# A change to a kernel

A Trainium2 kernel in raw Bass. Each change is traced through the code before it is run; then its result is given, and at the end why.

## The inputs

From the reference program:

~~~python
D_MODEL = 2048
BATCH = 1
SEQ = 256
DEPTH = 2
HEAD_DIM = 128
MIX_WIDTH = 2048
Q_BLOCK = 128
ROPE_THETA = 10000.0
EPS = 1e-6
MASKED = -1e30
FORCED = 1e9
NSA_HEADS = 8
NSA_KV_GROUPS = 2
NSA_CMP_LEN = 32
NSA_CMP_STRIDE = 16
NSA_CMP_HIDDEN = 256
NSA_SEL_LEN = 64
NSA_SEL_TOPN = 16
NSA_WINDOW = 512
DIFF_HEADS = 4
DIFF_QK_DIM = 64
DIFF_V_DIM = 128
DSA_HEADS = 12
DSA_KV_HEADS = 4
IDX_HEADS = 16
IDX_DIM = 64
DSA_TOPK_MAX = 256
MEM_HEADS = 4
MEM_LEN = 256
EVEN_SPLITS = (
    NSA_HEADS * HEAD_DIM,
    6 * NSA_KV_GROUPS * HEAD_DIM,
    NSA_HEADS * 3,
    NSA_HEADS * HEAD_DIM,
    DIFF_HEADS * 2 * DIFF_QK_DIM,
    DIFF_HEADS * 2 * DIFF_QK_DIM,
    DIFF_HEADS * DIFF_V_DIM,
    DIFF_HEADS * DIFF_V_DIM,
    MEM_HEADS * HEAD_DIM,
    MEM_HEADS * HEAD_DIM,
)
EVEN_IN = sum(EVEN_SPLITS)
ODD_IN = sum(ODD_SPLITS)
DEPTH_2 = 1
POOL_WIDTH = 1024
POOL_WINDOWS = (2, 4, 8, 16)
POOL_GROUPS = len(POOL_WINDOWS)
POOL_GROUP = POOL_WIDTH // POOL_GROUPS
def setup_inputs(seed=0):
    out = dict(first_inputs(seed))
    for name, value in second_inputs(seed + 1).items():
        if name != "x":
            out[name + "_2"] = value
    return out
def setup_inputs(seed=0):
    import zlib
    import numpy as np
    out = dict(_drawn_inputs(seed))
    spreads = {}
    factors = {'norm_gain': 3.049,
     'mem_norm_gain': 8.0,
     'mem_qk_gain': 8.0,
     'nsa_qk_gain': 8.0,
     'diff_qk_gain': 5.539,
     'diff_lambda': 7.103,
     'diff_subln_gain': 6.381,
     'dsa_qk_gain': 8.0,
     'g_mix_2': 4.806,
     'g_cross_2': 8.0,
     'g_mem_2': 8.0,
     'g_ffn_2': 64.0,
     'g_final_2': 7.839}
    for name, (base, spread) in spreads.items():
        noise = np.random.default_rng([zlib.crc32(name.encode()), seed]).standard_normal(out[name].shape)
        drawn = base * np.exp(spread * noise) if base else spread * noise
        out[name] = __import__('jax').numpy.asarray(drawn.astype(out[name].dtype))
    for name, factor in factors.items():
        out[name] = (out[name] * factor).astype(out[name].dtype)
    return out
~~~

## The kernel

This version passes the check below. Parts that the changes do not touch are left out, as marked.

~~~python
import math
from contextlib import ExitStack
import concourse.bass as bass
from concourse import mybir
import numpy as np
F32 = mybir.dt.float32
F32R = mybir.dt.float32r
BF16 = mybir.dt.bfloat16
I32 = mybir.dt.int32
U32 = mybir.dt.uint32
ALU = mybir.AluOpType
ACT = mybir.ActivationFunctionType
AX = mybir.AxisListType.X
P = 128
D = 2048
S = 256
NT = S // P
KC = D // P
# ... lines 19 to 31 left out
def tables():
# ... lines 33 to 67 left out
    out["iota"] = np.tile(np.arange(P, dtype=f)[None], (P, 1))
# ... lines 69 to 74 left out
def build(nc, A, out, stop=None, dbg=None):
    with ExitStack() as ctx:
        _build(nc, A, out, ctx, stop, dbg)
def _build(nc, A, out, ctx, stop, dbg):
    def sb(name, shape, dt=F32):
        return ctx.enter_context(nc.sbuf_tensor(name, shape, dt))
    def sem(name):
        return ctx.enter_context(nc.semaphore(name))
    ps = ctx.enter_context(nc.psum_tensor("ps", [P, 8, 512], F32))
# ... lines 84 to 90 left out
    work = sb("work", [P, WORK])
# ... lines 92 to 97 left out
    def W(off, *shape):
        n = int(np.prod(shape))
        assert off + n <= WORK, (off, shape)
        v = work[:, off:off + n]
        if len(shape) == 2:
            v = v.rearrange("p (a b) -> p a b", a=shape[0])
        elif len(shape) == 3:
            v = v.rearrange("p (a b c) -> p a b c", a=shape[0], b=shape[1])
        return v
    landed = [sem(f"landed{s}") for s in range(RAW)]
    hi_done = sem("hi_done")
    lo_done = sem("lo_done")
    item_used = sem("item_used")
    group_done = sem("group_done")
    evac_act = sem("evac_act")
    evac_dve = sem("evac_dve")
    norm_sum = sem("norm_sum")
    norm_var = sem("norm_var")
    norm_sd = sem("norm_sd")
    norm_r = sem("norm_r")
    over = sem("over")
    act_step = sem("act_step")
    dve_step = sem("dve_step")
    sq_ready = sem("sq_ready")
    sq_free = sem("sq_free")
    turn_ready = sem("turn_ready")
    turn_act = sem("turn_act")
    turn_dve = sem("turn_dve")
    s_ready = sem("s_ready")
    m_ready = sem("m_ready")
    p_ready = sem("p_ready")
    a_ready = sem("a_ready")
    t_ready = sem("t_ready")
    pt_ready = sem("pt_ready")
    o_ready = sem("o_ready")
    o_used = sem("o_used")
    rel_ready = sem("rel_ready")
    relu_done = sem("relu_done")
    rel_used = sem("rel_used")
    const_in = sem("const_in")
    mem_in = sem("mem_in")
    late_in = sem("late_in")
    moved = sem("moved")
    x_in = sem("x_in")
    fin_in = sem("fin_in")
    fin_sum = sem("fin_sum")
    fin_var = sem("fin_var")
    fin_sd = sem("fin_sd")
# ... lines 146 to 151 stand in the diff
    gate_ready = sem("gate_ready")
    gate_used = sem("gate_used")
    c_hi_done = sem("c_hi_done")
    c_lo_done = sem("c_lo_done")
    c_used = sem("c_used")
    kv_out = sem("kv_out")
    out_done = sem("out_done")
    items = []
    evacs = [(0, 0)]
    class Gemm:
        def __init__(self, w, c0, c1, dst, step=COLS):
            self.step = step
            self.first = len(items) // 4
            self.dst = dst
            self.widths = []
            self.act0, self.dve0 = evacs[-1]
            self.adds = dst is None
            for c in range(c0, c1, step):
                n = min(step, c1 - c)
                self.widths.append(n)
                evacs.append((evacs[-1][0] + (not self.adds), evacs[-1][1] + 1))
                for j in range(4):
                    at = 4 * KC // 4 * P * c + j * P * 4 * n
                    items.append(Item(w[at:at + P * 4 * n].rearrange("(p x) -> p x", p=P), (4, n)))
    Y = W(0, NT, D)
    M_PROJ = Y[:, :, 0:1024]
    MK, MV = [W(11520, 4, S), W(15520, 4, S)], [W(12544, NT, 512), W(16544, NT, 512)]
    MQT = [W(15616, 4, S), W(14496, 4, S)]
    MKV, MKV1 = W(4096, NT, 512), W(5120, NT, 512)
    MV1, MK1 = W(13568, NT, 512), W(14592, 4, S)
    B_PROJ = W(4096, NT, 2048)
    BQT, BKT = W(8192, 8, S), W(10240, 4, S)
    A_PROJ = W(4096, NT, 3608)
    AQT, AKT = W(11312, 8, S), W(13360, 8, S)
    SCR = 17728
    SQ, TA, TB_ = SCR, SCR + 768, SCR + 1536
    TAB = SCR + 2304
    C_PROJ = W(4096, NT, 5200)
    CQT, CKT = W(14496, 12, S), None
    IQT, IKZ = W(14496, 8, S), W(16544, 2, S)
    def cols(t, a, b):
        return t[:, :, a:b]
    def part(name, k):
        return A[f"{name}.{k}"]
    g_memkv = [None, None]
# ... lines 197 to 205 left out
    for j in range(2):
        for q in range(4):
            items.append(Item(A["cmp_w1"][j, q], (8, CMP_HID)))
# ... lines 209 to 228 left out
    for j in range(4):
        items.append(Item(A["w_co_2"][j], (4, 512)))
    pq_first = len(items) // 4
    pq_act0, pq_dve0 = evacs[-1]
    evacs.append((evacs[-1][0] + 4, evacs[-1][1] + 4))
    for g in range(4):
        for j in range(4):
            items.append(Item(A["w_pq_2"][g, j], (4, 512)))
# ... lines 237 to 247 left out
    class Turn:
        def __init__(self, blocks, split=False, dve_only=False):
            self.first, self.blocks, self.split = len(turn_counts) - 1, blocks, split
            for b, (_, outs) in enumerate(blocks):
# ... lines 252 to 255 left out
                elif (self.first + b) % 2 == 0 and not dve_only:
# ... lines 257 to 280 left out
    PTB = W(SCR + 1024, 2, 4, P)
# ... lines 282 to 294 left out
    plan = {}
# ... lines 296 to 394 left out
    IOTA = W(20704, P)
# ... lines 396 to 403 left out
    PQT = W(0, KC, S)
    SKT = W(4096, 2, P)
    SC = W(8192, NT, 16, P)
    V16 = W(12288, NT, 16, 16)
# ... lines 408 to 411 left out
    OTHER = 18432
    PICK = W(8192, 8, 256)
    KEYS = W(16128, NT, 3, P)
    SKN = W(16896, 2, P)
    MXK = W(16896, NT, 8)
    I16U = W(17152, NT * 16, 16).bitcast(U32)
    CI16U = W(17664, 3, NT * 8, 16).bitcast(U32)
    plan["sk"] = Turn([([SKN[:, j] for j in range(2)], [(SKT, (0, P), (0, 2 * P), None)])])
# ... lines 420 to 441 left out
    def stop_items():
        return {"L0": 4 * g_m[1].first, "L1": 4 * g_in2.first, "L2": 4 * g_xk.first, "L3": 4 * pq_first}[stop] + 2
    @block.sync
    def _(sp):
        for t in range(NT):
            sp.dma_start(Y[:, t], A["mem"][t * P:(t + 1) * P]).then_inc(mem_in, 16)
        for n in range(n_static if stop is None else stop_items()):
# ... lines 449 to 453 left out
            if n == RAW - 1:
                for t in range(NT):
                    sp.dma_start(x[:, t], A["x"][0, t * P:(t + 1) * P]).then_inc(x_in, 16)
        if stop is not None:
            return
        uu = A["w_u_t"]
        vv = A["w_v_2"][0].rearrange("(r c) d -> c r d", c=E1)
# ... lines 461 to 470 left out
    class Steps:
# ... lines 472 to 478 left out
        def meet(self):
            self.arrive()
            self.wait_all()
# ... lines 482 to 495 left out
        def side(self, program, n):
            if program is not None:
                self.slot = n - self.base
                next(program, None)
        def rest(self, program):
            self.slot = 10 ** 6
            for _ in program:
                pass
    @block.tensor
    def _(pe):
        st = Steps(pe, None)
        def gemm(g, side=None):
            n_full = sum(w == g.step for w in g.widths)
            def group(i, q, width):
                par = (g.first + q) % 2
                for j in range(4):
                    pe.wait_ge(lo_done, 4 * i + (4 * g.first + j + 1))
                    n = 4 * g.first + j
                    for k in range(4):
                        c = 4 * j + k
                        for t in range(NT):
# ... lines 517 to 522 left out
                            mm = pe.matmul(o, lo, wh, start=False, stop=(c == KC - 1))
                    mm.then_inc(item_used, 1)
                    if side is not None:
                        st.side(side, 4 * (g.first + i) + j)
            def emptied(i):
                if not isinstance(i, int) or g.dve0 + i - 1 > 0:
                    if not g.adds:
                        pe.wait_ge(evac_act, i + (g.act0 - 1))
                    pe.wait_ge(evac_dve, i + (g.dve0 - 1))
# ... lines 532 to 546 left out
        def turn(T):
            for _ in turn_steps(T):
                pass
        def turn_steps(T):
            for b, (srcs, outs) in enumerate(T.blocks):
# ... lines 552 to 558 left out
                for i, s in enumerate(srcs):
                    rows, w = s.shape[0], s.shape[-1]
                    mm = pe.transpose(ps[0:w, 4 + n % 4, i * P:i * P + rows], s, ident[0:rows, 0:rows])
                mm.then_inc(turn_ready, 1)
                if b % 2 == 1:
                    yield
        def scores(n):
# ... lines 566 to 569 left out
            for i in range(2):
                o = ps[:, 4 + n % 2, i * w:(i + 1) * w]
                if u["mask"] is not None:
                    pe.matmul(o, identb[:], u["mask"][:, u["tile"], 0:w], start=(i == 0), stop=False,
                              skip_group_check=True)
                    mm = pe.matmul(o, u["q"][i], u["k"][i][:, 0:w], start=False, stop=True, skip_group_check=True)
                else:
                    mm = pe.matmul(o, u["q"][i], u["k"][i][:, 0:w], start=(i == 0), stop=True,
                                   skip_group_check=True)
            mm.then_inc(s_ready, 1)
        reworked = [0]
        def attend(T):
            for _ in attend_steps(T):
                pass
        def attend_steps(T):
# ... lines 585 to 588 left out
            for r in range(N + 1):
                n = T.first + r
                if r + 1 < N:
                    scores(n + 1)
                if r < N:
                    u = units[n]
                    if u["kind"] in ("diff", "dilated"):
                        reworked[0] += 1
                        pe.wait_ge(a_ready, reworked[0])
                    else:
                        pe.wait_ge(p_ready, n + 1)
                    pt = 6 if T.aside else 6 + n % 2
                    if n >= (1 if T.aside else 2):
                        pe.wait_ge(pt_ready, n if T.aside else n - 1)
                    m = 0
                    for i in range(len(u["v"])):
                        for c in range(u["nk"]):
                            mm = pe.transpose(ps[:, pt, m * P:(m + 1) * P],
                                              PB[:, n % 2, i, c * P:(c + 1) * P], ident[:])
                            m += 1
                    mm.then_inc(t_ready, 1)
                if r >= 1:
                    n -= 1
                    u = units[n]
                    pe.wait_ge(pt_ready, n + 1)
                    if n >= (1 if T.aside else 2):
                        pe.wait_ge(o_used, n if T.aside else n - 1)
                    for i in range(len(u["v"])):
                        o = ps[:, 7 if T.aside else n % 2, i * P:(i + 1) * P]
                        for c in range(u["nk"]):
                            mm = pe.matmul(o, PTB[:, n % 2, i * u["nk"] + c], u["v"][i](c),
                                           start=(c == 0), stop=(c == u["nk"] - 1))
                    mm.then_inc(o_ready, 1)
                yield
        def layer_head(name_x, gm):
            turn(plan[name_x])
            st.meet()
            gemm(gm)
            st.meet()
        def memory_side(l):
            yield
            yield from st.meet_at(AT_MEM_ROOTS)
            yield from st.meet_at(AT_MEM_HEADS)
            yield from st.meet_at(AT_MEM_TURN)
            yield from turn_steps(plan[f"mq{l}"])
            yield from st.meet_at(AT_MEM)
            yield from attend_steps(plan[f"am{l}"])
        def norm_phases():
# ... lines 637 to 643 stand in the diff
                for q in range(4):
                    n = 4 * cmp_first + 4 * j + q
                    pe.wait_ge(lo_done, n + 1)
                    for l in range(8):
                        o = ps[:, j, 0:CMP_HID]
                        a = j * 1024 + (8 * q + l) * 32
                        hi, lo = blk_hi[:, a:a + P], blk_lo[:, a:a + P]
                        wh = w_hi[:, n % 2, l * CMP_HID:(l + 1) * CMP_HID]
                        wl = w_lo[:, n % 2, l * CMP_HID:(l + 1) * CMP_HID]
                        first, last = q + l == 0, q == 3 and l == 7
                        pe.matmul(o, hi, wh, start=first, stop=False)
                        pe.matmul(o, hi, wl, start=False, stop=False)
                        mm = pe.matmul(o, lo, wh, start=False, stop=last)
                    mm.then_inc(item_used, 1)
        def nsa_side():
            yield from st.meet_at(AT_A_SQUARES)
            yield from st.until(AT_A_ROOTS - 1)
            yield from st.meet_at(AT_A_ROOTS)
            yield from st.meet_at(AT_A_HEADS)
        def index_side():
            yield from memory_side(1)
            yield from st.until(AT_ROPE - 1)
            yield from st.meet_at(AT_ROPE)
            yield from st.until(AT_TURN - 1)
            yield from st.meet_at(AT_TURN)
            yield from turn_steps(plan["iq"])
            yield from turn_steps(plan["ik"])
            yield from st.meet_at(AT_SCORES)
            for v in range(16):
                t, b = v // 8, v % 8
                if v >= 2:
                    pe.wait_ge(relu_done, v - 1)
                for i in range(2):
                    mm = pe.matmul(ps[:, 4 + v % 2, i * S:(i + 1) * S], IQT[:, b, t * P:(t + 1) * P], IKZ[:, i],
                                   start=(i == 0), stop=True, skip_group_check=True)
                mm.then_inc(rel_ready, 1)
                if v % 2 == 1:
                    yield
            yield from st.until(AT_SQUARES - 1)
            yield from st.meet_at(AT_SQUARES)
            yield from st.until(AT_ROOTS - 1)
            yield from st.meet_at(AT_ROOTS)
            yield from st.meet_at(AT_HEADS)
        st.meet()
        turn(plan["mem0"])
# ... lines 689 to 794 left out
        st.meet()
        turn(plan["dq"])
        turn(plan["dk"])
        st.meet()
        attend(plan["ad"])
        st.meet()
        turn(plan["y2"])
        st.meet()
        gemm(g_out2)
        st.meet()
        if stop == "L2":
            return
        st.meet()
        turn(plan["mem2"])
        st.meet()
        gemm(g_xk)
        gemm(g_xv)
        st.meet()
        turn(plan["xk"])
        turn(plan["x3"])
        st.meet()
        gemm(g_xq)
        st.meet()
        turn(plan["xq"])
        st.meet()
        attend(plan["ax"])
        st.meet()
        turn(plan["y3"])
        st.meet()
        for j in range(4):
            n = 4 * co_first + j
            pe.wait_ge(lo_done, n + 1)
            for t in range(NT):
                o = ps[:, 2 * (j % 2) + t, :]
                if j >= 2 and t == 0:
                    pe.wait_ge(evac_dve, co_dve0 + j - 1)
                for k in range(4):
                    hi, lo = hT_hi[:, k, t * P:(t + 1) * P], hT_lo[:, k, t * P:(t + 1) * P]
                    wh, wl = w_hi[:, n % 2, k * 512:(k + 1) * 512], w_lo[:, n % 2, k * 512:(k + 1) * 512]
                    pe.matmul(o, hi, wh, start=(k == 0), stop=False)
                    pe.matmul(o, hi, wl, start=False, stop=False)
                    mm = pe.matmul(o, lo, wh, start=False, stop=(k == 3))
            mm.then_inc(item_used, 1)
        st.meet()
        if stop == "L3":
# ... lines 840 to 846 stand in the diff
                pe.wait_ge(evac_dve, pq_dve0 + g - 1)
            for j in range(4):
                n = 4 * (pq_first + g) + j
                pe.wait_ge(lo_done, n + 1)
                for k in range(4):
                    for c in range(4):
                        o = ps[:, 2 * (g % 2) + c // 2, (c % 2) * S:(c % 2 + 1) * S]
                        a = k * 512 + c * P
                        first = j + k == 0 and c % 2 == 0
                        last = j == 3 and k == 3
                        kc = 4 * j + k
                        pe.matmul(o, w_hi[:, n % 2, a:a + P], hT_hi[:, kc], start=first, stop=False,
                                  skip_group_check=True)
                        pe.matmul(o, w_hi[:, n % 2, a:a + P], hT_lo[:, kc], start=False, stop=False,
                                  skip_group_check=True)
# ... lines 862 to 875 stand in the diff
            pe.wait_ge(gelu_done, 4 * i + (q * QTR + s + 1))
            o = ps[:, s % 2, 0:S]
            for k in range(KC):
                wh, wl = w_hi[:, s % 2, k * P:(k + 1) * P], w_lo[:, s % 2, k * P:(k + 1) * P]
                pe.matmul(o, wh, hT_hi[:, k], start=(k == 0), stop=False)
                pe.matmul(o, wh, hT_lo[:, k], start=False, stop=False)
                mm = pe.matmul(o, wl, hT_hi[:, k], start=False, stop=(k == KC - 1))
            mm.then_inc(item_used, 1)
        def dense(i, s, g):
            n = g * STEPS + s + 1
            b = s % 2
            pe.wait_ge(hot_ready, 4 * i + n)
            pe.wait_ge(gate_used, 4 * i + n)
            for k in range(TG):
                o = ps[:, 2 + b, k * QTR:(k + 1) * QTR]
                for n in range(3):
                    mm = pe.matmul(o, hot_r[:, b, k], hot_g[:, b, n, k], start=n == 0, stop=n == 2)
            mm.then_inc(gate_ready, 1)
        def outputs(i, s, q, first, last):
            pe.wait_ge(lo_done, 4 * i + (v_first[q] + s + 1))
            pe.wait_ge(c_lo_done, 4 * i + (q * QTR + s + 1))
            for k in range(KC):
                o = ps[:, k // 2, (k % 2) * S:(k % 2 + 1) * S]
                wh, wl = w_hi[:, s % 2, k * P:(k + 1) * P], w_lo[:, s % 2, k * P:(k + 1) * P]
                new = first and k % 2 == 0 and (q == 0 or k < 8)
                pe.matmul(o, wh, c_hi[:, s % 2], start=new, stop=False, skip_group_check=True)
                pe.matmul(o, wh, c_lo[:, s % 2], start=False, stop=False, skip_group_check=True)
                mm = pe.matmul(o, wl, c_hi[:, s % 2], start=False,
                               stop=last and (q == PARTS - 1 or k < 8), skip_group_check=True)
            mm.then_inc(item_used, 1)
        LOOPS = QTR // RAW
        with pe.Fori(0, LOOPS) as i:
            for s in range(RAW):
                activations(i, s, 0)
        st.meet()
        st.meet()
        st.meet()
        turn(plan["keys"])
        pe.drain().then_inc(gate_ready, 2)
        st.meet()
        with pe.Fori(0, LOOPS) as i:
            for s in range(RAW):
                activations(i, s, 1)
                dense(i, s, 0)
        st.meet()
        for q in range(PARTS):
# ... lines 922 to 936 left out
            elif q + 1 < PARTS:
# ... lines 938 to 974 left out
    def _(act):
        st = Steps(act, act_step)
# ... lines 977 to 979 left out
        def load(dst, src):
            act.dma_start(dst, src).then_inc(late_in, 16)
            late[0] += 16
        def loaded():
            act.wait_ge(late_in, late[0])
        def split(q, s, size):
# ... lines 986 to 988 left out
            act.activation(w_hi[:, s % 2, 0:size], raw[:, s, 0:size], ACT.Copy).then_inc(hi_done, 1)
        def ahead(n):
            n += 2
            split(n // 4, n % 4, items[n].size if n < n_static else 2048)
        def gemm(g, side=None):
            def evac(i):
# ... lines 995 to 1000 left out
                act.activation(dst, ps[:, 2 * par, 0:w], ACT.Copy, scale=sm(NR)).then_inc(evac_act, 1)
            for i in range(len(g.widths)):
                for j in range(4):
                    ahead(4 * (g.first + i) + j)
# ... lines 1005 to 1009 left out
        def turn(T):
            for _ in turn_steps(T):
                pass
        def turn_steps(T):
            for b, (srcs, outs) in enumerate(T.blocks):
                n = T.first + b
                if T.split:
                    act.wait_ge(turn_ready, n + 1)
                    for hi, lo, (c0, c1), gain in outs:
                        act.activation(hi, ps[:, 4 + n % 4, c0:c1], ACT.Copy,
                                       scale=1.0 if gain is None else gain).then_inc(turn_act, 1)
                elif n % 2 == 0:
                    act.wait_ge(turn_ready, n + 1)
                    for dst, (r0, r1), (c0, c1), scale in outs:
# ... lines 1024 to 1026 left out
                        act.activation(dst, src, ACT.Copy, scale=scale or 1.0).then_inc(turn_act, 1)
                if b % 2 == 1:
                    yield
        def attend(T):
            for _ in attend_steps(T):
                pass
        def attend_steps(T):
            N = len(T.units)
            for r in range(N + 1):
# ... lines 1036 to 1046 left out
                if r >= 1:
# ... lines 1048 to 1054 left out
                    act.activation(PTB[:, n % 2, 0:m], ps[:, pt, 0:m * P].rearrange("p (m q) -> p m q", m=m),
                                   ACT.Copy).then_inc(pt_ready, 1)
                yield
        def rows_in(src):
            for t in range(NT):
                load(Y[:, t], src[t * P:(t + 1) * P])
            loaded()
# ... lines 1062 to 1079 left out
        def squares(jobs):
            for j, (src, n, dh, *_, where) in enumerate(jobs):
# ... lines 1082 to 1091 left out
        def qk(jobs, tables=(), mid=None, end=None):
            for _ in squares(jobs):
                pass
            loaded()
            st.meet()
            for dst, src in tables:
                load(dst, src)
# ... lines 1099 to 1102 left out
            loaded()
# ... lines 1104 to 1109 left out
        def gain_rows(pairs):
            for slot, ap in pairs:
                load(gsm[:, slot, 0:ap.shape[-1]], ap.partition_broadcast(P))
        def layer_head(name_x, gm):
# ... lines 1114 to 1117 left out
            loaded()
# ... lines 1119 to 1130 left out
        def nsa_side():
            yield from st.meet_at(AT_A_SQUARES)
            yield from squares(J_a)
            loaded()
# ... lines 1135 to 1139 left out
        def index_side():
            yield from memory_side(1)
            yield from st.until(AT_ROPE - 1)
            loaded()
# ... lines 1144 to 1158 left out
            load(ROPE_IN, A["rope128"])
            yield from squares(J_c)
            loaded()
# ... lines 1162 to 1166 left out
        load(ident[:], A["ident"])
        load(gains[:], A["gains"])
        gain_rows([(3, A["mem_qk_gain"][0, 0]), (1, A["mem_qk_gain"][0, 1]), (2, A["mem_qk_gain"][1, 1])])
        loaded()
        act.wait_ge(mem_in, 32)
        st.meet()
        act.dma_start(W(SCR, NT, S), A["causal"]).then_inc(const_in, 16)
        act.dma_start(W(SCR + 1024, P), A["ident"]).then_inc(const_in, 16)
# ... lines 1175 to 1189 left out
        gain_rows([(0, A["diff_qk_gain"][0, 0]), (1, A["diff_qk_gain"][0, 1]), (2, A["diff_subln_gain"][0])])
        load(LAM.rearrange("p a b -> p (a b)"), A["diff_lambda"][0].rearrange("a b -> (a b)").partition_broadcast(P))
# ... lines 1192 to 1196 left out
        qk(J_b, tables=[(ROPE64, A["rope64"])],
# ... lines 1198 to 1205 left out
        gain_rows([(j, A["nsa_qk_gain"][0, j]) for j in range(4)])
        load(PET, A["pe_t"])
        load(W2, A["cmp_w2"])
        load(ROPE_C, A["rope_cmp"])
        load(VIS, A["cmp_vis"])
        load(ROPE_A, A["rope128"])
# ... lines 1212 to 1215 left out
        loaded()
# ... lines 1217 to 1220 left out
        for n in range(4 * cmp_first, 4 * cmp_first + 8):
            ahead(n)
# ... lines 1223 to 1230 left out
        def place_values():
            for g in range(2):
                for r in range(4):
                    load(VBD[64 * g + 16 * r:64 * g + 16 * r + N_CMP, r * P:(r + 1) * P], VCR[0:N_CMP, g])
# ... lines 1235 to 1255 left out
        load(MK[1], mk_kept)
        load(MV[1], mv_kept)
# ... lines 1258 to 1262 left out
        gain_rows([(3, A["mem_qk_gain"][1, 0])])
        layer_head("x1", g_m[1])
        gain_rows([(0, A["dsa_qk_gain"][0, 0]), (1, A["dsa_qk_gain"][0, 1])])
        load(ROPE64_IN, A["rope64"])
# ... lines 1267 to 1289 left out
        load(WPOOL.rearrange("p (g c) e -> p g c e", g=4), A["w_pool_2"][0].rearrange("g (c p) e -> p g c e", p=P))
        load(POOLM, A["pool"].rearrange("p s g t -> p (s g) t"))
        load(sm(176, 8), A["pool_scale_2"])
        act.dma_start(posi[:], A["positions_2"]).then_inc(late_in, 16)
        late[0] += 16
        load(inv2[:], A["inv2"])
        gemm(g_in2)
        loaded()
        st.meet()
        st.meet()
        act.activation(ANG_CS, ANG_R, ACT.Sin)
        st.meet()
        for b in range(2):
            act.activation(MIXT[:, 2 * b:2 * b + 2], ps[:, b, :].rearrange("p (a t) -> p a t", a=2), ACT.Copy)
        load(COUNT, A["dil_count"])
        load(W(16896, NT, S), A["dil_mask"])
        loaded()
        st.meet()
        st.meet()
        for c in range(8):
            act.activation(hT_hi[:, c], ps[:, c // 2, (c % 2) * S:(c % 2 + 1) * S], ACT.Copy,
                           scale=sm(176 + c)).then_inc(mix_hi, 1)
        st.meet()
        turn(plan["dq"])
        turn(plan["dk"])
        st.meet()
        attend(plan["ad"])
        st.meet()
        turn(plan["y2"])
        st.meet()
        gemm(g_out2)
        st.meet()
        if stop == "L2":
            return finish(act, x)
        rows_in(A["mem_2"])
        turn(plan["mem2"])
        factors(Y)
        st.meet()
        gemm(g_xk)
        gemm(g_xv)
        st.meet()
        turn(plan["xk"])
        turn(plan["x3"])
        factors(x)
        st.meet()
        gemm(g_xq)
        st.meet()
        turn(plan["xq"])
        st.meet()
        attend(plan["ax"])
# ... lines 1340 to 1375 stand in the diff
            act.wait_ge(item_used, 4 * i + (u_first[q] + s + 1))
            act.activation(CTS[q % 2][:, bass.ds(4 * i + s, 1)].rearrange("p a t -> p (a t)"), ps[:, s % 2, 0:S],
                           ACT.Gelu_apprx_tanh).then_inc(gelu_done, 1)
        def u_split(i, s, q):
            split(i + (u_first[q] // 4 + (s + 2) // 4), (s + 2) % 4, 2048)
        def u_part(q):
            with act.Fori(0, LOOPS) as i:
                for s in range(RAW):
                    u_split(i, s, q)
                    activate(i, s, q)
        def high(i, s, q):
            if not isinstance(i, int) or 4 * i + s >= 2:
                act.wait_ge(item_used, 4 * i + (v_first[q] + s - 1))
            act.activation(c_hi[:, s % 2], CTS[q % 2][:, bass.ds(4 * i + s, 1)].rearrange("p a t -> p (a t)"),
                           ACT.Copy).then_inc(c_hi_done, 1)
        LOOPS = QTR // RAW
        u_part(0)
        st.meet()
        act.activation(SC16, SC16, ACT.Exp)
        st.meet()
        st.meet()
        turn(plan["keys"])
        st.meet()
        u_part(1)
        st.meet()
        for q in range(PARTS):
            def v_step(i, s, last):
                if not (last and s == 3):
                    high(i + (s + 1) // 4, (s + 1) % 4, q)
                if not (last and s >= 2 and q == PARTS - 1):
                    split(i + (v_first[q] // 4 + (s + 2) // 4), (s + 2) % 4, 2048)
            high(0, 0, q)
            for s in range(RAW):
                v_step(0, s, False)
            with act.Fori(1, LOOPS - 1) as i:
                for s in range(RAW):
                    v_step(i, s, False)
            for s in range(RAW):
                v_step(LOOPS - 1, s, True)
            st.meet()
            if q + 1 < PARTS:
                if q + 2 < PARTS:
                    u_part(q + 2)
                else:
                    act.dma_start(XD, x_dram.rearrange("t p d -> p t d")).then_inc(fin_in, 16)
                st.meet()
                if q + 2 == PARTS:
                    act.dma_start(GFIN, A["g_final_2"].partition_broadcast(P)).then_inc(fin_in, 16)
# ... lines 1424 to 1434 left out
    def _(dve):
        st = Steps(dve, dve_step)
# ... lines 1437 to 1444 left out
        def ahead(n):
            n += 2
            split(n // 4, n % 4, items[n].size if n < n_static else 2048)
        def gemm(g, side=None):
            def evac(i):
# ... lines 1450 to 1458 left out
                e.then_inc(evac_dve, 1)
            for i in range(len(g.widths)):
                for j in range(4):
                    ahead(4 * (g.first + i) + j)
# ... lines 1463 to 1467 left out
        def turn(T):
            for _ in turn_steps(T):
                pass
        def turn_steps(T):
            for b, (srcs, outs) in enumerate(T.blocks):
# ... lines 1473 to 1482 left out
                elif n % 2 == 1:
# ... lines 1484 to 1494 left out
        def attend(T):
            for _ in attend_steps(T):
                pass
        def attend_steps(T):
            N = len(T.units)
            for r in range(N + 2):
# ... lines 1501 to 1530 left out
                if r >= 2:
# ... lines 1532 to 1542 left out
                    elif u["kind"] == "diff":
# ... lines 1544 to 1567 left out
        def rotate(*args):
            for _ in rotate_steps(*args):
# ... lines 1570 to 1587 left out
        def qk(jobs, mid=None, first=None):
            for _ in qk_steps(jobs, mid, first, ROPE):
                pass
        def qk_steps(jobs, mid, first, rope_table, at=None):
# ... lines 1592 to 1606 left out
            for (src, n, dh, *_), o in zip(jobs, offs):
# ... lines 1608 to 1795 left out
        for n in range(4 * cmp_first, 4 * cmp_first + 8):
            ahead(n)
# ... lines 1798 to 1925 left out
            dve.tensor_tensor(r[1], x2, sn, ALU.mult)
            dve.tensor_tensor(r[2], x2, cs, ALU.mult)
            done(dve.tensor_tensor(r[3], x1, sn, ALU.mult))
            dve.tensor_tensor(x1, r[0], r[1], ALU.subtract)
            done(dve.tensor_tensor(x2, r[2], r[3], ALU.add))
        st.meet()
        turn(plan["dq"])
        turn(plan["dk"])
        st.meet()
        attend(plan["ad"])
        st.meet()
        turn(plan["y2"])
        st.meet()
        gemm(g_out2)
        st.meet()
        if stop == "L2":
            return
        st.meet()
        turn(plan["mem2"])
        factors()
        st.meet()
        gemm(g_xk)
        gemm(g_xv)
        st.meet()
        turn(plan["xk"])
        turn(plan["x3"])
        factors()
        st.meet()
        gemm(g_xq)
        st.meet()
        turn(plan["xq"])
        st.meet()
        attend(plan["ax"])
        st.meet()
        turn(plan["y3"])
        st.meet()
        for j in range(4):
            ahead(4 * co_first + j)
            dve.wait_ge(item_used, 4 * co_first + j + 1)
            for t in range(NT):
                xs = x[:, t, j * 512:(j + 1) * 512]
                e = dve.tensor_tensor(xs, xs, ps[:, 2 * (j % 2) + t, :], ALU.add)
            e.then_inc(evac_dve, 1)
        st.meet()
        if stop == "L3":
# ... lines 1971 to 1994 stand in the diff
            done(e)
            for vals, idx, data, other in jobs:
                dve.max_index(idx[:, 0:8], vals[:, 0:8], data)
            for vals, idx, data, other in jobs:
                e = dve.match_replace(other, vals[:, 0:8], data, TAKEN)
            done(e)
            yield
            for vals, idx, data, other in jobs:
                e = dve.max(vals[:, 8:16], other)
            done(e)
            for vals, idx, data, other in jobs:
                e = dve.max_index(idx[:, 8:16], vals[:, 8:16], other)
# ... lines 2007 to 2016 stand in the diff
                done(dve.tensor_tensor(CAND.rearrange("p h (a b) -> p h a b", a=16),
                                       vv[:, :, 0].unsqueeze(3).broadcast_to([P, 8, 16, 16]),
                                       vv[:, :, 1].unsqueeze(2).broadcast_to([P, 8, 16, 16]), ALU.add))
                yield
                for h in range(0, 8, 2):
                    yield from top16([(SC16[:, t, h + i], CI16U[:, 0, 8 * t + h + i], CAND[:, h + i],
                                       W(OTHER + i * 2 * P, 2 * P)) for i in range(2)])
            done(dve.tensor_scalar(CI16U[:, 1], CI16U[:, 0], 4, None, ALU.logical_shift_right))
            done(dve.tensor_scalar(CI16U[:, 2], CI16U[:, 0], 15, None, ALU.bitwise_and))
            for j in range(2):
                done(dve.tensor_copy(CI16F.rearrange("p t h k -> p (t h) k"), CI16U[:, 1 + j]))
                for t in range(NT):
                    ii = I16F[:, t].rearrange("p (h j) k -> p h j k", j=2)[:, :, j]
                    pk = PICK.rearrange("p h (a b) -> p h a b", a=16)
                    done(dve.tensor_tensor(pk, CI16F[:, t].unsqueeze(3).broadcast_to([P, 8, 16, 16]),
                                           IOTA[:, 0:16].unsqueeze(1).unsqueeze(1).broadcast_to([P, 8, 16, 16]),
                                           ALU.is_equal))
                    yield
                    done(dve.tensor_tensor(pk, pk, ii.unsqueeze(2).broadcast_to([P, 8, 16, 16]), ALU.mult))
                    yield
                    done(dve.tensor_reduce(hv(KEYS[:, t, j], 8), pk, AX, ALU.add))
                    yield
            for t in range(NT):
# ... lines 2040 to 2049 stand in the diff
                next(choosing, None)
        for _ in choosing:
            pass
        st.meet()
        st.meet()
        for t in range(NT):
            done(dve.tensor_reduce(MXK[:, t], SC16[:, t], AX, ALU.add))
            done(dve.reciprocal(MXK[:, t], MXK[:, t]))
            done(dve.tensor_tensor(hv(KEYS[:, t, 2], 8), SC16[:, t], MXK[:, t].unsqueeze(2).broadcast_to([P, 8, 16]),
                                   ALU.mult))
        st.meet()
        turn(plan["keys"])
        dve.drain().then_inc(gate_used, 2)
        st.meet()
        def hots(i, s, g):
            dve.wait_ge(gate_ready, 4 * i + (g * STEPS + s + 1))
            tokens = bass.ds(4 * TG * i + TG * s, TG)
            dve.tensor_tensor(hot_e[:, s % 2], IOTA_B[:, g * QTR:(g + 1) * QTR].unsqueeze(1).broadcast_to([P, TG, QTR]),
                              E2B[:, tokens].unsqueeze(2).broadcast_to([P, TG, QTR]), ALU.is_equal
                              ).then_inc(hv_ready, 1)
            dve.tensor_tensor(hot_r[:, s % 2], IOTA_B.unsqueeze(1).broadcast_to([P, TG, P]),
                              E1B[:, tokens].unsqueeze(2).broadcast_to([P, TG, P]), ALU.is_equal)
            dve.wait_ge(hv_ready, 4 * i + (g * STEPS + s + 1))
            dve.tensor_tensor(hot_g[:, s % 2], hot_e[:, s % 2].unsqueeze(1).broadcast_to([P, 3, TG, QTR]),
                              GATES[:, :, tokens].unsqueeze(3).broadcast_to([P, 3, TG, QTR]), ALU.mult
                              ).then_inc(hot_ready, 1)
        def weigh(i, s, g):
            dve.wait_ge(gate_ready, 4 * i + (g * STEPS + s + 3))
            c = CTS[g % 2][:, :, bass.ds(4 * TG * i + TG * s, TG)]
            dve.tensor_tensor(c, c, ps[:, 2 + s % 2, 0:TG * QTR].rearrange("p (t e) -> p e t", t=TG), ALU.mult
                              ).then_inc(gate_used, 1)
        def weave(q, g):
            def step(i, s, last=False):
                more = not (last and s == RAW - 1)
                if more:
                    hots(i + (s + 1) // RAW, (s + 1) % RAW, g)
                if q is not None:
                    u_split(i, s, q)
                weigh(i, s, g)
            hots(0, 0, g)
            with dve.Fori(0, LOOPS - 1) as i:
                for s in range(RAW):
                    step(i, s)
            for s in range(RAW):
                step(LOOPS - 1, s, True)
        dve.tensor_copy(IOTA_B, IOTA)
# ... lines 2096 to 2150 left out
def kernel(**inputs):
# ... lines 2152 to 2162 left out
    a["sub_keys"] = c(np.stack([a.pop("sub_keys_1_2")[0], a.pop("sub_keys_2_2")[0]]))
# ... lines 2164 to 2198 left out
~~~

## The check

Each version is built for the chip and then run in the instruction-level simulator with its race detector on. The run must end, and the outputs must be finite and agree with the reference within bounds. A version can fail by a data race, a semaphore race, a deadlock, NaN or inf, wrong values, a read of memory that it has not written, or a refusal by the build. The simulator fills memory that was never written with NaN and refuses most reads of bytes that still belong to an earlier tile. The race detector takes semaphore waits and drains, with what follows from them, as order. Queue order serves between TensorE's matmuls and transposes, except in the row-tile case below; on another engine it does not order a compute instruction's write after an earlier compute instruction's read, whatever the distance. It also counts as data races, when nothing orders them, two engines on one PSUM bank and 32-partition quadrant, reads included; two matmuls from different row tiles of one tiling mode into one bank and quadrant; and two Pool instructions in which different Q7 cores both read or both write the same 16 partitions, the cores being counted from each operand's start partition. A wait on an engine's compute instruction covers its earlier compute instructions. Most reads of SBUF or PSUM bytes last written under another tensor's name are refused, padding included.

## Change 1, to the kernel above

~~~diff
--- before.py
+++ after.py
@@ -146,6 +146,9 @@
     dve_out = sem("dve_out")
     mix_hi = sem("mix_hi")
     gelu_done = sem("gelu_done")
+    key_ready = sem("key_ready")
+    key_act = sem("key_act")
+    key_dve = sem("key_dve")
     hv_ready = sem("hv_ready")
     hot_ready = sem("hot_ready")
     flushed = sem("flushed")
@@ -637,7 +640,7 @@
             for _ in range(4):
                 st.meet()
         def qk_phases():
-            for _ in range(3):
+            for _ in range(2):
                 st.meet()
         def cmp_gemm():
             for j in range(2):
@@ -840,7 +843,20 @@
             return
         norm_phases()
         turn(plan["x4"])
-        st.meet()
+        turn(plan["sk"])
+        st.meet()
+        def key_scores(g):
+            pe.wait_ge(evac_act, pq_act0 + g + 1)
+            pe.wait_ge(evac_dve, pq_dve0 + g + 1)
+            if g >= 2:
+                pe.wait_ge(key_act, g - 1)
+                pe.wait_ge(key_dve, g - 1)
+            for t in range(NT):
+                for i in range(4):
+                    c = 4 * g + i
+                    mm = pe.matmul(ps[:, 4 + (2 * g + t) % 4, i * P:(i + 1) * P], PQT[:, c, t * P:(t + 1) * P],
+                                   SKT[:, c % 2], start=True, stop=True)
+                mm.then_inc(key_ready, 1)
         for g in range(4):
             if g >= 2:
                 pe.wait_ge(evac_act, pq_act0 + g - 1)
@@ -862,14 +878,9 @@
                         mm = pe.matmul(o, w_lo[:, n % 2, a:a + P], hT_hi[:, kc], start=False, stop=last,
                                        skip_group_check=True)
                 mm.then_inc(item_used, 1)
-        st.meet()
-        turn(plan["sk"])
-        st.meet()
-        for t in range(NT):
-            for c in range(16):
-                pe.matmul(ps[:, 4 * t + c // 4, (c % 4) * P:(c % 4 + 1) * P], PQT[:, c, t * P:(t + 1) * P],
-                          SKT[:, c % 2], start=True, stop=True)
-        st.meet()
+                if j == 2 and g > 0:
+                    key_scores(g - 1)
+        key_scores(3)
         st.meet()
         def activations(i, s, q):
             pe.wait_ge(lo_done, 4 * i + (u_first[q] + s + 1))
@@ -1340,36 +1351,37 @@
         st.meet()
         turn(plan["y3"])
         st.meet()
+        load(IOTA, A["iota"])
+        for j in range(2):
+            load(SKN[:, j], A["sub_keys"][j])
         for j in range(4):
             ahead(4 * co_first + j)
+        loaded()
         st.meet()
         if stop == "L3":
             return finish(act, x)
         norm(x)
         act.dma_start(x_dram.rearrange("t p d -> p t d"), x[:]).then_inc(moved, 16)
-        load(IOTA, A["iota"])
-        for j in range(2):
-            load(SKN[:, j], A["sub_keys"][j])
         turn(plan["x4"])
+        turn(plan["sk"])
         st.meet()
         def pq_evac(g):
             act.wait_ge(item_used, 4 * (pq_first + g) + 4)
             act.activation(PQT[:, 4 * g:4 * g + 2], ps[:, 2 * (g % 2), :].rearrange("p (a t) -> p a t", a=2),
                            ACT.Copy).then_inc(evac_act, 1)
+        def take_scores(g):
+            act.wait_ge(key_ready, 2 * g + 1)
+            act.activation(SC[:, 0, 4 * g:4 * g + 4], ps[:, 4 + 2 * g % 4, :].rearrange("p (a t) -> p a t", a=4),
+                           ACT.Copy).then_inc(key_act, 1)
         for g in range(4):
             for j in range(4):
                 ahead(4 * (pq_first + g) + j)
                 if j == 1 and g > 0:
                     pq_evac(g - 1)
+                if j == 2 and g > 0:
+                    take_scores(g - 1)
         pq_evac(3)
-        loaded()
-        st.meet()
-        turn(plan["sk"])
-        st.meet()
-        st.meet()
-        for b in range(4):
-            act.activation(SC[:, b // 4, (b % 4) * 4:(b % 4 + 1) * 4], ps[:, b, :].rearrange("p (a t) -> p a t", a=4),
-                           ACT.Copy)
+        take_scores(3)
         act.drain().then_inc(gelu_done, 2)
         st.meet()
         def activate(i, s, q):
@@ -1971,24 +1983,12 @@
             return
         norm(x)
         turn(plan["x4"])
+        turn(plan["sk"])
         st.meet()
         def pq_evac(g):
             dve.wait_ge(item_used, 4 * (pq_first + g) + 4)
             dve.tensor_copy(PQT[:, 4 * g + 2:4 * g + 4], ps[:, 2 * (g % 2) + 1, :].rearrange("p (a t) -> p a t", a=2)
                             ).then_inc(evac_dve, 1)
-        for g in range(4):
-            for j in range(4):
-                ahead(4 * (pq_first + g) + j)
-                if j == 1 and g > 0:
-                    pq_evac(g - 1)
-        pq_evac(3)
-        st.meet()
-        turn(plan["sk"])
-        st.meet()
-        st.meet()
-        for b in range(4, 8):
-            dve.tensor_copy(SC[:, b // 4, (b % 4) * 4:(b % 4 + 1) * 4], ps[:, b, :].rearrange("p (a t) -> p a t", a=4))
-        st.meet()
         def top16(jobs):
             for vals, idx, data, other in jobs:
                 e = dve.max(vals[:, 0:8], data)
@@ -2007,10 +2007,13 @@
             done(e)
             yield
         def choose():
-            for t in range(NT):
-                for c in range(0, 16, 2):
-                    yield from top16([(V16[:, t, c + i], I16U[:, 16 * t + c + i], SC[:, t, c + i], W(OTHER + i * P, P))
-                                      for i in range(2)])
+            for g in range(4):
+                dve.wait_ge(key_act, g + 1)
+                dve.wait_ge(key_dve, g + 1)
+                for c in range(4 * g, 4 * g + 4, 2):
+                    for t in range(NT):
+                        yield from top16([(V16[:, t, c + i], I16U[:, 16 * t + c + i], SC[:, t, c + i],
+                                           W(OTHER + i * P, P)) for i in range(2)])
             done(dve.tensor_copy(I16F.rearrange("p t c k -> p (t c) k"), I16U))
             for t in range(NT):
                 vv = V16[:, t].rearrange("p (h j) k -> p h j k", j=2)
@@ -2040,10 +2043,27 @@
                 done(dve.tensor_copy(MXK[:, t], SC16[:, t, :, 0]))
                 done(dve.tensor_tensor(SC16[:, t], SC16[:, t], MXK[:, t].unsqueeze(2).broadcast_to([P, 8, 16]),
                                        ALU.subtract))
+        def take_scores(g):
+            dve.wait_ge(key_ready, 2 * g + 2)
+            dve.tensor_copy(SC[:, 1, 4 * g:4 * g + 4], ps[:, 5 + 2 * g % 4, :].rearrange("p (a t) -> p a t", a=4)
+                            ).then_inc(key_dve, 1)
+        choosing = choose()
+        for g in range(4):
+            for j in range(4):
+                ahead(4 * (pq_first + g) + j)
+                if j == 1 and g > 0:
+                    pq_evac(g - 1)
+                if j == 2 and g > 0:
+                    take_scores(g - 1)
+                elif g > 1 or j > 2 and g > 0:
+                    next(choosing)
+                    next(choosing)
+        pq_evac(3)
+        take_scores(3)
+        st.meet()
         LOOPS = QTR // RAW
         def u_split(i, s, q):
             split(i + (u_first[q] // 4 + (s + 2) // 4), (s + 2) % 4, 2048)
-        choosing = choose()
         for n in range(QTR):
             u_split(n // 4, n % 4, 0)
             for _ in range(2):
~~~

### Trace

1. Hunks in order.
 - Three semaphores are added: `key_ready`, `key_act`, `key_dve`.
 - PE `qk_phases` goes from `range(3)` to `range(2)`.
 - PE: `turn(plan["sk"])` moves to directly after x4. `key_scores(g)` is added on banks 4–7, and three meets and the old score loop go.
 - ACT: the IOTA and SKN loads move ahead of the co loop, with `loaded()`. `take_scores` reads banks 4 and 6 into SC[:, 0], and three meets go.
 - DVE: `turn(plan["sk"])` moves and three meets go.
 - `choose` is ordered by group with two waits.
 - DVE `take_scores` reads banks 5 and 7, and 14 `next(choosing)` calls run inside the pq loop.

2. Meets in the last layer.
 - PE before: after x4, after pq, after sk, after scores, and one more, making five. After: one behind sk and one behind `key_scores(3)`, making two.
 - ACT before: five, the last behind `act.drain()`. After: two.
 - DVE before: five. After: two.
 - Each engine loses three, so this region balances by itself.

3. Banks.
 - PE writes `4 + (2 * g + t) % 4`: g=0 gives 4, 5; g=1 gives 6, 7; g=2 gives 4, 5; g=3 gives 6, 7.
 - ACT reads `4 + 2 * g % 4`, which parses as 4 + ((2g) % 4): 4, 6, 4, 6.
 - DVE reads 5, 7, 5, 7.
 - ACT waits for `key_ready` 2g+1 (t=0) and DVE for 2g+2 (t=1).
 - Reuse at g=2 waits for `key_act` 1 and `key_dve` 1, which are the takes of g=0.
 - The pq groups stay in banks 0–3, so no bank is shared.
 - Four `start=True` matmuls write one bank at disjoint columns. The Trainium skill's PSUM page says `first_mm` clears bits and not data. Nothing accumulates afterwards, so the earlier columns survive.

4. PQT readiness. `key_scores(g)` waits for `pq_act0 + g + 1` and `pq_dve0 + g + 1`. The older wait at g uses `g - 1` for the evacuation of group g-2, so g+1 is the evacuation of group g. SKT is written by `turn(plan["sk"])` before the meet that precedes this loop, which orders it.

5. Could the pq loop deadlock?
 - PE at group 1, j=2 has raised `item_used` for j=0, 1, 2 before it enters `key_scores(0)`.
 - ACT and DVE run `pq_evac(0)` at j=1 behind `ahead(...)`, which concerns item j=3 of the group. Its two-slot buffer needs at most j=1 used.
 - At j=2 `ahead` prepares the next group's j=0 and needs j=2 used, which has been raised already. Then `take_scores(0)` waits for PE, which is free to run.
 - At the end, `pq_evac(3)` comes before `take_scores(3)` on both engines, matching `key_scores(3)`. No cycle.

6. `choose` inside the loop.
 - `top16` yields twice, so one group gives 2 × 2 × 2 = 8 yields.
 - Nexts: g=1 j=3 runs 1–2; g=2 j=0, 1, 3 run 3–8; g=3 j=0, 1, 3 run 9–14.
 - Number 9 enters group 1 and needs `key_dve` 2. DVE raised that in `take_scores(1)` at g=2, j=2, earlier on its own queue.
 - `key_act` 2 comes from ACT at its own g=2, j=2 and depends on no later DVE work.
 - Fourteen is below 32, so no StopIteration arises. Groups 2 and 3 run after the closing meet.

7. Bytes under `choose` and the moved loads.
 - In work columns, PQT is 0–4096, SKT 4096–4352, SC 8192–12288, V16 12288–12800, SKN 16896–17152, I16U from 17152, OTHER from 18432, IOTA 20704–20832. These do not overlap.
 - MXK shares SKN's columns but is written long after the sk transposes, with a meet between.
 - PICK overlies SC only after all `top16` calls.
 - The loads start after the meet behind `turn(plan["y3"])`, so earlier users are finished. `loaded()` plus the next meet orders SKN before the PE transposes.
 - Whether `norm(x)` uses those columns as scratch stands in omitted lines.

8. `qk_phases`: does any matching meet go on ACT or DVE?
 - The diff edits neither `def qk` on ACT nor `qk_steps` on DVE, and those engines still run `qk(J_b, ...)`.
 - PE's `nsa_side`, the interleaved form of the same work, keeps three meets: `AT_A_SQUARES`, `AT_A_ROOTS`, `AT_A_HEADS`. The old three corresponded to the ends of squares, roots and heads in ACT's `qk`.
 - Step 2 showed the other removals cancel without this one. The PE call sites are in omitted lines, but the helper has no other visible purpose.

9. Consequence when PE reaches such a call.
 - It passes the squares and roots meets and skips the heads meet. Its next work in the pattern used elsewhere is a `turn` of the heads.
 - The transposes read the projection rows while DVE is still multiplying and rotating them in place. Nothing else orders the source of such a `turn` of the heads: `turn` signals its consumers by `turn_ready`, and here only the meet tells PE that its source is ready.
 - The engines run independently and synchronize only through semaphores, as the Trainium skill's architecture page states. A PE read and a DVE write of the same SBUF bytes are then unordered.

10. Does a hang come first? PE is one arrival short from there on, so ACT and DVE can stall at a later meet, or at this one while PE waits for a turn bank. That stall follows the first transposes, whose reads are already unordered with the heads phase. The bodies of `arrive` and `wait_all` are left out, so the exact point of the stall is open.

11. Weighing. The new key-score pipeline closes on its own waits. The lost PE meet in `qk_phases` has no partner removal and is met in an early layer, well before the new code. The forecast is a data race between PE transposes and DVE's head writes, with a hang as the nearest alternative. A pass would need `qk_phases` to have no caller.

Verdict before the run: it fails with a data race (chance of passing: 8 in 100).

### Result

The version failed with a data race.

~~~text
RaceCondition: Single-core race (core 0)
WRITE(work) without proper synchronization with prior op READ(work) which is PE instruction #417, but this WRITE is only synchronized with PE instructions through #416.
Prior Instruction I-1386 :  PE Matmult wait:S[turn_dve]>=10 out=[dt.float32@ps_set+2048:[[4096, 128], [1, 128]]] in=[dt.float32@ident_set:[[128, 128], [1, 128]], dt.float32@work_set+4096:[[20832, 128], [1, 128]]] start_tensor_calc=True stop_tensor_calc=True is_transpose=True tile_size=(128, 128) tile_position=(0, 0) 
Current Instruction I-15151 : DVE TensorTensor wait:S[dve_step]>=2 out=[dt.float32@work_set+4096:[[20832, 128], [1, 512]]] in=[dt.float32@work_set+18496:[[20832, 128], [1, 512]], dt.float32@gsm_set+128:[[512, 128], [0, 4], [1, 128]]] op=AluOpType.mult  update:S[dve_step]++1
~~~

## Trying a fix

Steps 8 and 9 of the trace found this fault. PE instruction #417, I-1386, transposes `work` from column 4096, the start of `B_PROJ`, while DVE's I-15151 multiplies gains into 512 columns there. `qk_phases` with `range(2)` lacks the third meet; `range(3)` restores it.

~~~diff
--- before.py
+++ after.py
@@ -641,5 +641,5 @@
                 st.meet()
         def qk_phases():
-            for _ in range(2):
+            for _ in range(3):
                 st.meet()
         def cmp_gemm():
~~~

With three meets PE again waits out squares, roots and heads before it transposes, and every engine counts alike. The new code then runs for the first time: banks 4 to 7 alternate by group, `choose` has fourteen of its yields taken inside the loop, and the loads of `SKN` and `IOTA` come earlier. The omitted scratch of `norm` and the start of the u loop are what could still fail; steps 3 to 6 hold. Chance of passing: 77 in 100.

The patched version passed the check.

The run confirms that the third meet clears the reported race; the patched version was not run on a chip. The patch cures the fault and gives up only the dropped meet, none of the key-score pipeline.

The text before the patch calls `work` column 4096 "the start of `B_PROJ`". `MKV = W(4096, NT, 512)` starts there too. The message's gain operand, `[0, 4], [1, 128]`, means four heads of 128 columns, which fit `MKV`, while `B_PROJ` has keys of `DIFF_QK_DIM = 64`, so the memory keys are likely meant; the call site is left out.

## Why change 1 failed

The check takes only semaphore waits and drains, with what follows from them, as order between two engines, so a write on DVE needs such a chain from PE's earlier read of the same bytes. Before the change the third `st.meet()` of `qk_phases` held PE back until the heads phase was over.

A chip would be harmed too. The Trainium skill's architecture page says that engines run in parallel and synchronize only through semaphores, so PE can transpose keys before their gain is applied.

The trace in hindsight. The forecast of a data race was right. Steps 8 and 9 decided it, with step 2 showing that the removals in the last layer balance at three per engine.

Step 8 rested partly on left-out lines, since the PE callers of `qk_phases` are not printed; the message and the pass with `range(3)` settle that a caller exists. Step 10's doubt about a stall coming first is settled: the race was reported. Whether a hang would follow was not run.

Step 7's doubt about the scratch of `norm(x)` concerns lines that the patched version shares, and that version passed the check.

To carry over. When a change removes all-engine meets, count them per engine and per helper. A meet dropped on one engine whose partners keep theirs can let that engine start its next work one phase early, and it races where that work touches bytes of the skipped phase that no other wait orders.
